# A change to a kernel

A Trainium2 kernel in raw Bass. Each change is traced through the code before it is run; then its result is given, and at the end why.

## The inputs

From the reference program:

~~~python
D_MODEL = 1024
BATCH = 1
SEQ = 256
DEPTH = 2
CONV_CH = 512
CONV_WIDTH = 31
RET_HEADS = 4
RET_DK = 128
RET_DV = 256
RET_CHUNK = 128
RET_ROPE_BASE = 10000.0
NSA_HEADS = 8
NSA_GROUPS = 2
NSA_HPG = NSA_HEADS // NSA_GROUPS
NSA_DH = 64
NSA_N_BRANCH = 3
CMP_BLOCK = 32
CMP_STRIDE = 16
CMP_HIDDEN = 256
SEL_BLOCK = 64
SEL_TOPK = 16
SEL_QBLOCK = 64
WINDOW = 512
WIN_QBLOCK = 128
ROPE_THETA = 500000.0
ROT_DIM = NSA_DH // 4
N_EXPERTS = 64
N_EXPERT_GROUPS = 8
TOPK_GROUPS = 4
TOPK = 8
D_EXPERT = 256
D_SHARED = 256
ROUTED_SCALE = 2.5
MOE_TOKEN_BLOCK = 128
N_BRANCHES = 3
DN_ALPHA = (2.0 * DEPTH) ** 0.25
DN_BETA = (8.0 * DEPTH) ** -0.25
LN_EPS = 1e-5
NEG = -1e30
D_IN = sum(IN_WIDTHS)
kernel_name = "hybrid_conv_retnet_nsa_moe_deepnorm"
~~~

The reference program's inputs, by name, type and shape:

~~~text
x: float32 [1, 256, 1024]
positions: int32 [1, 256]
w_in: float32 [2, 1024, 8472]
conv_dw: float32 [2, 31, 512]
conv_db: float32 [2, 512]
conv_ln_g: float32 [2, 512]
conv_ln_b: float32 [2, 512]
conv_w_pw: float32 [2, 512, 1024]
ret_w_o: float32 [2, 1024, 1024]
nsa_pe_k: float32 [2, 32, 64]
nsa_w1_k: float32 [2, 2048, 256]
nsa_w2_k: float32 [2, 256, 64]
nsa_pe_v: float32 [2, 32, 64]
nsa_w1_v: float32 [2, 2048, 256]
nsa_w2_v: float32 [2, 256, 64]
nsa_w_o: float32 [2, 512, 1024]
w_out: float32 [2, 1024, 1024]
ln1_g: float32 [2, 1024]
ln1_b: float32 [2, 1024]
router_w: float32 [2, 1024, 64]
router_b: float32 [2, 64]
moe_w1: float32 [2, 64, 1024, 256]
moe_w3: float32 [2, 64, 1024, 256]
moe_w2: float32 [2, 64, 256, 1024]
shared_w1: float32 [2, 1024, 256]
shared_w3: float32 [2, 1024, 256]
shared_w2: float32 [2, 256, 1024]
ln2_g: float32 [2, 1024]
ln2_b: float32 [2, 1024]
~~~

## The kernel

This version passes the check below. Parts that the changes do not touch are left out, as marked.

~~~python
from contextlib import ExitStack
import numpy as np
import concourse.bass as bass
from concourse import mybir
F32 = mybir.dt.float32
I32 = mybir.dt.int32
F32R = mybir.dt.float32r
ALU = mybir.AluOpType
ACT = mybir.ActivationFunctionType
AX = mybir.AxisListType
P = 128
L = 2
T = 256
TT = T // P
D = 1024
KD = D // P
CH = 512
KC = CH // P
TAPS = 31
RH, RDK, RDV = 4, 128, 256
NH, NG, DH = 8, 2, 64
HPG = NH // NG
CB, CS = 32, 16
NCMP = (T - CB) // CS + 1
CHID = 256
ROT = DH // 4
NE, NEG_, TOPG, TOPK = 64, 8, 4, 8
FE = 256
SCALE_ROUTED = 2.5
ALPHA = (2.0 * L) ** 0.25
EPS = 1e-5
NEG = -1e30
BANK = 512
WIDTHS = (CH, CH, RH * RDK, RH * RDK, RH * RDV, RH * RDV, NH * DH) + (NG * DH,) * 6 + (NH * 3, 3 * D)
(Z_CA, Z_CB, Z_RQ, Z_RK, Z_RV, Z_RG, Z_NQ, Z_KC, Z_VC, Z_KS, Z_VS, Z_KW, Z_VW, Z_NG, Z_MG, D_IN) = \
    [sum(WIDTHS[:i]) for i in range(len(WIDTHS) + 1)]
FULL_BLOCKS = D_IN // BANK
LAST_COLS = D_IN - FULL_BLOCKS * BANK
ITEMS = ["in"] * (FULL_BLOCKS + 1) + ["conv_pw", "ret_o0", "ret_o1", "w1_k", "w1_v",
                                      "nsa_o", "out0", "out1"]
RING = 2
SLOT = KD * BANK
EXPERT = 3 * KD * FE
E_SLOTS = 4
CAP = 64
PAIRS = NE // 2
ROUNDS = T // CAP
MAX_MORE = T * TOPK // CAP
E_ALL = NE + 1
Z0 = RING * SLOT
ARENA = max(Z0 + TT * D_IN, E_SLOTS * EXPERT)
CHAN_ROWS = TAPS + 3
RF = RDK // 2
NF = ROT // 2
FR = RF + NF
CONSTS = {"ident": P, "decay": RH * T, "mask": 2 * P, "cmp_add": TT * NCMP, "cmp_01": TT * NCMP, "freq": FR,
          "before": P, "ones": P, "count": T + CAP}
def shape_constants():
# ... lines 59 to 73 left out
    out["freq"] = np.tile(np.concatenate([ret, nsa])[None], (P, 1))
    out["before"] = (p[:, None] < p[None, :])
    out["ones"] = np.ones((P, P))
    out["count"] = np.tile(np.arange(1, T + CAP + 1)[None], (P, 1))
    return np.concatenate([out[k].reshape(P, n).astype(f) for k, n in CONSTS.items()], 1)
class Counts:
    def __init__(self, engine):
        self.engine = engine
        self.at = {}
    def done(self, ins, sem):
        ins.then_inc(sem, 1)
        self.at[sem.name] = self.at.get(sem.name, 0) + 1
        self.engine.wait_ge(sem, self.at[sem.name])
def build(nc, a, out):
    with ExitStack() as ctx:
        def sb(name, shape, dt=F32):
            return ctx.enter_context(nc.sbuf_tensor(name, shape, dt))
        def sem(name):
            return ctx.enter_context(nc.semaphore(name))
        consts = sb("consts", [P, sum(CONSTS.values())])
        c_at = dict(zip(CONSTS, np.cumsum([0] + list(CONSTS.values())).tolist()))
        def const(name):
            return consts[:, c_at[name]:c_at[name] + CONSTS[name]]
        ident = const("ident")
# ... lines 98 to 106 left out
        yT = sb("yT", [P, KD, T])
# ... lines 108 to 114 left out
        blocks_kv = shared_buf[:, 0:CB * NG * NCMP].rearrange("p (v c g n) -> p v c g n", v=2, c=CB // 2, g=NG)
        u_pad = shared_buf[:, 0:KC * (TAPS - 1 + T)].rearrange("p (k t) -> p k t", k=KC)
        E = sb("E", [P, 2, 4 * T])
        conv_acc = E[:, 0, :].rearrange("p (k t) -> p k t", k=KC)
        PT = sb("PT", [P, 4 * T])
        ret_p = PT[:, 0:2 * 3 * P].rearrange("p (b c) -> p b c", b=2)
        chan = sb("chan", [P, KC, CHAN_ROWS])
        chan_raw = E[0:CHAN_ROWS, 1, 0:CH]
        pe_raw = E[0:CB, 1, CH:CH + 2 * DH].rearrange("p (v d) -> p v d", v=2)
        peT = sb("peT", [DH, 2, CB])
        w2_kv = sb("w2_kv", [P, 2, 2, DH])
        hidT = sb("hidT", [P, 2, 2, NG * NCMP])
        hid = PT[0:NG * NCMP, 0:2 * CHID]
        k_cmp = sb("k_cmp", [NG * NCMP, DH])
        k_cmpT = sb("k_cmpT", [DH, NG * NCMP])
        v_cmp = sb("v_cmp", [NCMP, NG, DH])
        pcT = yT[0:NCMP, :, :].rearrange("p k t -> p (k t)").rearrange("p (t h q) -> p t h q", t=TT, h=NH)
        Ec = sb("Ec", [P, TT, NH, NCMP])
        pos_i = sb("pos_i", [P, TT + 1], I32)
        pos = sb("pos", [P, TT + 1])
        cos = sb("cos", [P, TT + 1, FR])
        sin = sb("sin", [P, TT + 1, FR])
# ... lines 137 to 155 left out
        product = yT[:, 0:2, :].rearrange("p k t -> p (k t)")
        hidden = qkT[:, 0, :, :]
        hiddenT = qkT[:, 1, :, :]
        ps = ctx.enter_context(nc.psum_tensor("ps", [P, 8, BANK], F32))
        def banks(b, n):
            return ps[:, b:b + n, :].rearrange("p b n -> p (b n)")
        pick = E[:, 1, 0:512].rearrange("p (b t a s) -> p b t a s", b=2, t=TT, a=2)
# ... lines 163 to 183 left out
        def lsem(name):
            layer_sems.append(sem(name))
            return layer_sems[-1]
        ring_loaded = [lsem(f"ring_loaded{s}") for s in range(RING)]
        item_done = lsem("item_done")
        chan_loaded, pe_loaded, w2_loaded = lsem("chan_loaded"), lsem("pe_loaded"), lsem("w2_loaded")
        norm_loaded, router_loaded = lsem("norm_loaded"), lsem("router_loaded")
        dve_step, act_step, pool_step = lsem("dve_step"), lsem("act_step"), lsem("pool_step")
# ... lines 192 to 204 left out
        y_taken = lsem("y_taken")
        ret_roped, nsa_roped = lsem("ret_roped"), lsem("nsa_roped")
        qk_turned, qk_ready = lsem("qk_turned"), lsem("qk_ready")
        ret_scores, ret_masked, ret_o, ret_o_copied = \
            lsem("ret_scores"), lsem("ret_masked"), lsem("ret_o"), lsem("ret_o_copied")
        ret_gated, ret_turned, yT_act, yT_dve = \
            lsem("ret_gated"), lsem("ret_turned"), lsem("yT_act"), lsem("yT_dve")
        nq_turned, nq_ready, nk_turned, nk_act, nk_dve = \
            lsem("nq_turned"), lsem("nq_ready"), lsem("nk_turned"), lsem("nk_act"), lsem("nk_dve")
        blocks_ready, hid_ready, hid_turned = lsem("blocks_ready"), lsem("hid_ready"), lsem("hid_turned")
        kv_cmp_done, kv_cmp_ready, k_cmp_turned, k_cmp_ready = \
            lsem("kv_cmp_done"), lsem("kv_cmp_ready"), lsem("k_cmp_turned"), lsem("k_cmp_ready")
        cmp_scores, cmp_shifted, cmp_exp, cmp_p, cmp_turned, cmp_pT, cmp_o = \
            [lsem(f"cmp_{n}") for n in ("scores", "shifted", "exp", "p", "turned", "pT", "o")]
        at_scores, at_masked, at_max, at_exp, at_turned, at_pT, at_o, at_o_taken = \
            [lsem(f"at_{n}") for n in ("scores", "masked", "max", "exp", "turned", "pT", "o", "o_taken")]
        nsa_ready, nsa_turned, nsa_oT = lsem("nsa_ready"), lsem("nsa_turned"), lsem("nsa_oT")
        m_ready, m_turned, mT_act, mT_dve = lsem("m_ready"), lsem("m_turned"), lsem("mT_act"), lsem("mT_dve")
        x1_ready, x1_turned, x1T_act, x1T_dve = \
            lsem("x1_ready"), lsem("x1_turned"), lsem("x1T_act"), lsem("x1T_dve")
        out_done = lsem("out_done")
        router_done, score_ready = lsem("router_done"), lsem("score_ready")
        up_loaded = [lsem(f"up_loaded{s}") for s in range(E_SLOTS)]
        down_loaded = [lsem(f"down_loaded{s}") for s in range(E_SLOTS)]
        up_done = lsem("up_done")
        silu_done = lsem("silu_done")
# ... lines 231 to 252 left out
        at = {name: n for n, name in enumerate(ITEMS)}
        def ring_slot(item):
            return ring[:, item % RING, :]
        w_up = [arena[:, s * 2 * KD * FE:(s + 1) * 2 * KD * FE].rearrange("p (w k f) -> p w k f", w=2, k=KD)
# ... lines 257 to 259 left out
        m_buf = z[:, :, 0:D]
        ret_out = z[:, :, Z_RQ:Z_RQ + RH * RDV]
        nsa_out = z[:, :, Z_NQ:Z_NQ + NH * DH]
        def up_loads(p, m, b):
            return 16 * p + 8 * (1 + b - slot_of(m, b)) + 32
        def down_loads(p, m, b):
            return 8 * p + 4 * (1 + b - slot_of(m, b)) + 16
        def slot_of(m, b):
            return (1 + 2 * m + b) % E_SLOTS
        def pipeline(eng, step):
            def peeled(p):
                step(p, p % 4, lambda d: 0 <= p + d < PAIRS)
            for p in range(2):
                peeled(p)
            with eng.Fori(0, (PAIRS - 4) // 4) as i:
                for j in range(4):
                    step(4 * i + (2 + j), (2 + j) % 4, lambda d: True)
            for p in range(PAIRS - 2, PAIRS + 1):
                peeled(p)
        def further_rounds(eng, step):
            wanted = eng.value_load(listed[0:1, 0:1], min_val=0, max_val=MAX_MORE)
            with eng.Fori(0, MAX_MORE // 8) as a:
                with eng.If(wanted > a * 8):
                    with eng.Fori(0, 2) as i:
                        for m in range(2):
                            with eng.If(wanted > a * 8 + i * 4 + 2 * m):
                                step(a * 4 + i * 2 + (PAIRS + m), m)
        def round_expert(eng, p, b):
            return eng.value_load(listed[0:1, bass.ds(2 * p + (1 + b - 2 * PAIRS), 1)], min_val=0, max_val=NE - 1)
        def round_start(eng, p, b):
            return eng.value_load(listed[0:1, bass.ds(2 * p + (1 + b - 2 * PAIRS + MAX_MORE), 1)], min_val=CAP, max_val=T)
        UNITS = [(br, tt, g) for br in range(2) for tt in range(TT) for g in range(NG)]
        def layer_end(eng, l):
            eng.sem_inc(engine_at_end, 1)
            eng.wait_ge(layer_open, l + 2)
            eng.sem_inc(layer_entered, 1)
        block = ctx.enter_context(nc.Block())
        @block.sync
        def _(sp):
# ... lines 299 to 301 left out
            with sp.Fori(0, L) as l:
# ... lines 303 to 312 left out
                with sp.Fori(0, (FULL_BLOCKS - 2) // 2) as i:
                    for j in range(2):
                        sp.wait_ge(item_done, 2 * i + j + 1)
                        sp.sem_inc(wait_passed, 1)
                        sp.dma_start(ring_slot(j).rearrange("p (k n) -> p k n", k=KD),
# ... lines 318 to 336 left out
                for n in range(FULL_BLOCKS, len(ITEMS)):
# ... lines 338 to 340 left out
                    sp.dma_start(ring_slot(n)[0:parts, 0:k * cols].rearrange("p (k n) -> p k n", k=k), src) \
                        .then_inc(ring_loaded[n % RING], 16)
                def load_up(v, s, w1=None, w3=None):
                    for i, w in enumerate((w1, w3) if w1 is not None else (moe_w1[l, v - 1], moe_w3[l, v - 1])):
                        sp.dma_start(w_up[s][:, i, :, :], w).then_inc(up_loaded[s], 16)
                def load_down(v, s, w2=None):
                    sp.dma_start(w_down[s], w2 if w2 is not None else moe_w2[l, v - 1]).then_inc(down_loaded[s], 16)
                def load_ahead(p, m):
                    sp.wait_ge(pair_up, p + 1)
                    sp.sem_inc(wait_passed, 1)
                    for b in range(2):
                        load_up(2 * p + (5 + b), (2 * m + 5 + b) % E_SLOTS)
                    sp.wait_ge(pair_used, p + 1)
                    sp.sem_inc(wait_passed, 1)
                    for b in range(2):
                        load_down(2 * p + (3 + b), (2 * m + 3 + b) % E_SLOTS)
# ... lines 357 to 374 left out
                def load_more(p, m):
                    sp.wait_ge(pair_up, p - 1)
                    sp.sem_inc(wait_passed, 1)
                    experts = [round_expert(sp, p, b) for b in range(2)]
                    for b in range(2):
                        load_up(None, slot_of(m, b), moe_w1[l, experts[b]], moe_w3[l, experts[b]])
                    sp.wait_ge(pair_used, p)
                    sp.sem_inc(wait_passed, 1)
                    for b in range(2):
                        load_down(None, slot_of(m, b), moe_w2[l, experts[b]])
# ... lines 385 to 404 left out
        def _(pe):
            def turn_model(src, banks_at, ready=None):
                for t in range(TT):
                    if ready:
                        ready(t)
                    for k in range(KD):
                        last = pe.transpose(ps[:, banks_at + k // 2, (k % 2 * TT + t) * P:(k % 2 * TT + t + 1) * P],
                                            src[:, t, k::KD], ident)
                return last
            def item_ready(n):
                pe.wait_ge(ring_loaded[n % RING], 16 * (n // RING + 1))
            def project(n, pair):
                cols = BANK if n != FULL_BLOCKS else LAST_COLS
                w = ring_slot(n)[:, 0:KD * cols].rearrange("p (k n) -> p k n", k=KD)
                for t in range(TT):
                    for k in range(KD):
                        last = pe.matmul(ps[:, 2 * pair + t, 0:cols], xT[:, k, t * P:(t + 1) * P], w[:, k, :],
                                         start=(k == 0), stop=(k == KD - 1))
                last.then_inc(item_done, 1)
            def full_output(act, k_chunks, half, n, tile_done=None):
                item_ready(n)
                w = ring_slot(n)[:, 0:k_chunks * BANK].rearrange("p (k n) -> p k n", k=k_chunks)
                for t in range(TT):
                    for k in range(k_chunks):
                        last = pe.matmul(ps[:, 2 * t + half, :], act[:, k, t * P:(t + 1) * P], w[:, k, :],
                                         start=(k == 0), stop=(k == k_chunks - 1))
                    if tile_done:
                        last.then_inc(tile_done, 1)
                return last
            def wide_output(act, n):
                item_ready(n)
                w = ring_slot(n).rearrange("p (k n) -> p k n", k=KC)
                for t in range(TT):
                    for h in range(2):
                        for k in range(KC):
                            last = pe.matmul(ps[:, 2 * t + h, :], act[:, k, t * P:(t + 1) * P],
                                             w[:, k, h * BANK:(h + 1) * BANK], start=(k == 0), stop=(k == KC - 1))
                return last
            pe.wait_ge(boot, 32)
            pe.wait_ge(layer_open, 1)
            with pe.Fori(0, L) as l:
                turn_model(x, 4).then_inc(x_turned, 1)
                pe.wait_ge(xT_act, 1)
                pe.wait_ge(xT_dve, 1)
                def start_block(n):
                    item_ready(n)
                    if n >= 2:
                        pe.wait_ge(z_written, n - 1)
                    project(n, n % 2)
# ... lines 454 to 499 left out
                pe.wait_ge(z_written, FULL_BLOCKS + 1)
                wide_output(yT, at["conv_pw"]).then_inc(item_done, 1)
                def ret_score(h):
                    pe.wait_ge(qk_ready, h + 1)
                    if h >= 2:
                        pe.wait_ge(ret_masked, h - 1)
                    pe.matmul(ps[:, 4 + h % 2, 0:T], qkT[:, h, 1, 0:P], qkT[:, h, 0, :], start=True, stop=True)
                    pe.matmul(ps[:, 4 + h % 2, T:T + P], qkT[:, h, 1, P:T], qkT[:, h, 0, P:T],
                              start=True, stop=True).then_inc(ret_scores, 1)
                def ret_values(h):
                    pe.wait_ge(ret_masked, h + 1)
                    if h >= 2:
                        pe.wait_ge(ret_o_copied, h - 1)
                    o = ps[:, 6 + h % 2, :]
                    v = [z[:, t, Z_RV + h * RDV:Z_RV + (h + 1) * RDV] for t in range(TT)]
                    pe.matmul(o[:, 0:RDV], ret_p[:, h % 2, 0:P], v[0], start=True, stop=True)
                    pe.matmul(o[:, RDV:2 * RDV], ret_p[:, h % 2, P:2 * P], v[0], start=True, stop=False)
                    pe.matmul(o[:, RDV:2 * RDV], ret_p[:, h % 2, 2 * P:3 * P], v[1], start=False, stop=True) \
                        .then_inc(ret_o, 1)
                ret_score(0)
                for h in range(RH):
# ... lines 521 to 526 left out
                pe.wait_ge(yT_dve, 1)
                pe.wait_ge(y_taken, 1)
                full_output(yT, KD, 0, at["ret_o0"]).then_inc(item_done, 1)
                full_output(yT, KD, 1, at["ret_o1"]).then_inc(item_done, 1)
                pe.wait_ge(nsa_roped, 1)
                for t in range(TT):
# ... lines 533 to 544 left out
                def scores(u):
                    br, t, g = UNITS[u]
                    keys = (t + 1) * P
                    if u >= 2:
                        pe.wait_ge(at_masked, u - 1)
                    for h in range(HPG):
                        c = h * keys
                        last = pe.matmul(ps[:, 2 * (u % 2) + c // BANK, c % BANK:c % BANK + keys],
                                         nqT[:, t, g * HPG + h, :], nkT[:, br, g, 0:keys], start=True, stop=True)
                    last.then_inc(at_scores, 1)
                def turn_probs(u):
                    br, t, g = UNITS[u]
                    pe.wait_ge(at_exp, u + 1)
                    if u >= 1:
                        pe.wait_ge(at_pT, u)
                    e = E[:, u % 2, 0:HPG * (t + 1) * P].rearrange("p (h k) -> p h k", h=HPG)
                    for kc in range(t + 1):
                        for h in range(HPG):
                            last = pe.transpose(ps[:, 4 + kc, h * P:(h + 1) * P], e[:, h, kc * P:(kc + 1) * P], ident)
                    last.then_inc(at_turned, 1)
                def values(u):
                    br, t, g = UNITS[u]
                    pe.wait_ge(at_pT, u + 1)
                    if u >= 2:
                        pe.wait_ge(at_o_taken, u - 1)
                    off = (Z_VS, Z_VW)[br] + g * DH
                    for h in range(HPG):
                        for kc in range(t + 1):
                            last = pe.matmul(ps[:, 6 + u % 2, h * DH:(h + 1) * DH],
                                             PT[:, (kc * HPG + h) * P:(kc * HPG + h + 1) * P],
                                             z[:, kc, off:off + DH], start=(kc == 0), stop=(kc == t))
                    last.then_inc(at_o, 1)
                pe.wait_ge(nk_act, 2)
                pe.wait_ge(y_taken, 2)
                scores(0)
                scores(1)
                pe.wait_ge(nk_dve, 2)
                for u in range(len(UNITS)):
                    turn_probs(u)
                    if u + 2 < len(UNITS):
                        scores(u + 2)
                    values(u)
                pe.wait_ge(blocks_ready, 16)
                pe.wait_ge(at_o_taken, len(UNITS))
                for v, name in enumerate("kv"):
                    n = at[f"w1_{name}"]
                    item_ready(n)
                    w = ring_slot(n).rearrange("p (c h) -> p c h", c=CB // 2)
                    for c in range(CB // 2):
                        last = pe.matmul(ps[0:NG * NCMP, 6, v * CHID:(v + 1) * CHID], blocks_kv[:, v, c, :, :], w[:, c, :],
                                         start=(c == 0), stop=(c == CB // 2 - 1))
                    last.then_inc(item_done, 1)
                pe.wait_ge(hid_ready, 1)
                for v in range(2):
                    for half in range(2):
                        c = v * CHID + half * P
                        last = pe.transpose(ps[:, 7, (2 * v + half) * 32:(2 * v + half) * 32 + NG * NCMP],
                                            hid[:, c:c + P], ident[0:NG * NCMP, 0:NG * NCMP])
                last.then_inc(hid_turned, 1)
                pe.wait_ge(hid_ready, 2)
                pe.wait_ge(w2_loaded, 32)
                for half in range(2):
                    pe.matmul(ps[0:NG * NCMP, 4, 0:DH], hidT[:, 0, half, :], w2_kv[:, 0, half, :],
                              start=(half == 0), stop=(half == 1))
                for g in range(NG):
                    for half in range(2):
                        last = pe.matmul(ps[0:NCMP, 5, g * DH:(g + 1) * DH],
                                         hidT[:, 1, half, g * NCMP:(g + 1) * NCMP], w2_kv[:, 1, half, :],
                                         start=(half == 0), stop=(half == 1))
# ... lines 614 to 635 left out
                                         start=True, stop=True)
                last.then_inc(cmp_o, 1)
                pe.wait_ge(nsa_ready, 1)
                for k in range(KC):
                    for t in range(TT):
                        last = pe.transpose(ps[:, 4 + k // 2, (k % 2 * TT + t) * P:(k % 2 * TT + t + 1) * P],
                                            z[:, t, Z_NQ + k:Z_NQ + NH * DH:KC], ident)
                last.then_inc(nsa_turned, 1)
                pe.wait_ge(nsa_oT, 1)
                wide_output(yT, at["nsa_o"]).then_inc(item_done, 1)
                pe.wait_ge(m_ready, 1)
                turn_model(m_buf, 4).then_inc(m_turned, 1)
                pe.wait_ge(mT_act, 1)
                pe.wait_ge(mT_dve, 1)
                for h in range(2):
                    full_output(xT, KD, h, at[f"out{h}"], out_done)
                turn_model(x, 4, lambda t: pe.wait_ge(x1_ready, t + 1)).then_inc(x1_turned, 1)
                pe.wait_ge(x1T_act, 1)
                pe.wait_ge(x1T_dve, 1)
# ... lines 655 to 660 left out
                def up(s, t):
                    w13 = w_up[s].rearrange("p w k f -> p k w f")
                    for k in range(KD):
                        last = pe.matmul(ps[:, 4 + t, :], xT[:, k, t * P:(t + 1) * P], w13[:, k, :, :],
                                         start=(k == 0), stop=(k == KD - 1))
                    last.then_inc(up_done, 1)
                def turn_hidden():
                    for j in range(2):
                        for t in range(TT):
                            last = pe.transpose(ps[:, 6, (j * TT + t) * P:(j * TT + t + 1) * P],
                                                hidden[:, t, j::2], ident)
                    last.then_inc(hidden_turned, 1)
# ... lines 673 to 694 left out
                last.then_inc(pair_used, 1)
                def turn_picks(q, m, experts=None):
                    pe.wait_ge(pick_ready, q + 1)
                    for t in range(TT):
# ... lines 699 to 709 left out
                def gather(q, m):
                    pe.wait_ge(pickT_ready, q + 1)
                    for k in range(KD):
                        for t in range(TT):
                            last = pe.matmul(ps[:, 4 + k // 4, (k % 4) * P:(k % 4 + 1) * P], x[:, t, k::KD],
                                             pick[:, m % 2, t, :, :], start=(t == 0), stop=(t == TT - 1))
                    last.then_inc(gathered, 1)
                def pair_up_products(m):
                    for k in range(KD):
                        for b in range(2):
                            w13 = w_up[slot_of(m, b)].rearrange("p w k f -> p k w f")
                            last = pe.matmul(ps[b * CAP:(b + 1) * CAP, 6, :], xg[:, m % 2, k, b * CAP:(b + 1) * CAP],
                                             w13[:, k, :, :], start=(k == 0), stop=(k == KD - 1))
                    last.then_inc(pair_up, 1)
                def turn_pair_hidden():
                    for j in range(2):
                        last = pe.transpose(ps[:, 6, j * P:(j + 1) * P], h_pair[:, j::2], ident)
                    last.then_inc(h_turned, 1)
                def pair_down(m, h):
                    for j in range(2):
                        for b in range(2):
                            last = pe.matmul(ps[b * CAP:(b + 1) * CAP, 7, :], hT[:, m % 2, j, b * CAP:(b + 1) * CAP],
                                             w_down[slot_of(m, b)][:, j, h * BANK:(h + 1) * BANK],
                                             start=(j == 0), stop=(j == 1))
                    return last
                def scatter(m, h):
                    for t in range(TT):
                        for part in range(2):
                            last = pe.matmul(ps[:, 2 * t + h, :], pickT[:, m, t * P:(t + 1) * P], y_slots[:, part, :],
                                             start=False, stop=True, skip_group_check=True)
                    return last
# ... lines 741 to 799 left out
        def _(act):
            act.wait_ge(layer_open, 1)
            with act.Fori(0, L) as l:
                c = Counts(act)
                def copy(dst, src, signal=act_step):
                    c.done(act.activation(dst, src, ACT.Copy), signal)
                xT_flat = xT[:, :, :].rearrange("p k t -> p (k t)")
# ... lines 807 to 809 left out
                def z_block(n):
                    cols = BANK if n != FULL_BLOCKS else LAST_COLS
                    act.wait_ge(item_done, n + 1)
                    pair = 2 * (n % 2)
                    copy(z[:, :, n * BANK:n * BANK + cols], ps[:, pair:pair + 2, 0:cols], z_written)
# ... lines 815 to 830 left out
                with act.Fori(0, (FULL_BLOCKS - 4) // 2) as i:
                    for j in range(2):
                        act.wait_ge(item_done, 2 * i + j + 5)
                        act.activation(z[:, :, bass.ds(i * (2 * BANK) + (j + 4) * BANK, BANK)],
                                       ps[:, 2 * j:2 * j + 2, :], ACT.Copy).then_inc(z_written, 1)
# ... lines 836 to 838 left out
                def root(n, first=0):
                    act.wait_ge(var_ready, c.at.get(std_ready.name, 0) + 1)
                    c.done(act.activation(rstd[:, first:n], rstd[:, first:n], ACT.Sqrt), std_ready)
                for h in range(RH):
# ... lines 843 to 853 left out
                for h in range(RH):
                    act.wait_ge(ret_o, h + 1)
                    copy(ret_out[:, :, h * RDV:(h + 1) * RDV],
                         ps[:, 6 + h % 2, :].rearrange("p (t v) -> p t v", t=TT), ret_o_copied)
# ... lines 858 to 870 left out
                def exps(u):
                    br, t, g = UNITS[u]
                    keys = (t + 1) * P
                    act.wait_ge(at_max, u + 1)
                    for h in range(HPG):
                        e = E[:, u % 2, h * keys:(h + 1) * keys]
                        c.done(act.activation(e, e, ACT.Exp, bias=negmax[:, (u % 2) * HPG + h:(u % 2) * HPG + h + 1],
                                              accum_out=den[:, u, h:h + 1]), at_exp if h == HPG - 1 else act_step)
                def probs(u):
                    n = HPG * (UNITS[u][1] + 1) * P
                    act.wait_ge(at_turned, u + 1)
                    if u >= 1:
                        act.wait_ge(at_o, u)
                    copy(PT[:, 0:n], banks(4, 2)[:, 0:n], at_pT)
                exps(0)
                exps(1)
                for u in range(len(UNITS)):
                    probs(u)
                    if u + 2 < len(UNITS):
                        exps(u + 2)
                act.wait_ge(item_done, at["w1_v"] + 1)
                c.done(act.activation(hid, ps[0:NG * NCMP, 6, :], ACT.Silu), hid_ready)
                act.wait_ge(hid_turned, 1)
                copy(hidT[:, :, :, :], ps[:, 7, 0:4 * 32].rearrange("p (v h n) -> p v h n", v=2, h=2)[:, :, :, 0:NG * NCMP],
                     hid_ready)
                act.wait_ge(k_cmp_turned, 1)
                copy(k_cmpT[:, :], ps[0:DH, 6, 0:NG * NCMP], k_cmp_ready)
                act.wait_ge(cmp_shifted, 1)
                c.done(act.activation(Ec[:, :, :, :], Ec[:, :, :, :], ACT.Exp), cmp_exp)
                act.wait_ge(cmp_turned, 1)
                for t in range(TT):
                    copy(pcT[:, t, :, :].rearrange("p h q -> p (h q)"), banks(2 * t, 2)[0:NCMP, :], cmp_pT)
                act.wait_ge(nsa_turned, 1)
                copy(yT_flat[:, 0:2 * BANK], banks(4, 2), nsa_oT)
# ... lines 905 to 912 left out
                def silu(t):
                    act.activation(silu_a[:, t, :], ps[:, 4 + t, 0:FE], ACT.Silu).then_inc(silu_done, 1)
                def copy_hidden():
                    act.activation(hiddenT.rearrange("p j t -> p (j t)"), ps[:, 6, :], ACT.Copy) \
                        .then_inc(hiddenT_ready, 1)
# ... lines 918 to 922 left out
                def copy_gathered(q, m):
                    act.wait_ge(gathered, q + 1)
                    act.activation(xg[:, m % 2, :, :].rearrange("p k s -> p (k s)"), banks(4, 2), ACT.Copy) \
                        .then_inc(xg_ready, 1)
                def pair_silu_of(p):
                    act.wait_ge(pair_up, p + 1)
                    act.activation(silu_pair, ps[:, 6, 0:FE], ACT.Silu).then_inc(pair_silu, 1)
                def gated_output(m, h, signal):
                    g = (m - 1) % 4
                    act.activation(y_slots[:, 0, :], ps[:, 7, :], ACT.Copy, scale=slot_gate[:, g:g + 1]) \
                        .then_inc(signal, 1)
                def pair_step(p, m, has):
                    if has(-1):
                        act.wait_ge(y0_done, p)
                        gated_output(m, 0, y0_part)
                    if has(0):
                        pair_silu_of(p)
                    if has(-1):
                        act.wait_ge(pair_used, p + 1)
                        gated_output(m, 1, y1_part)
                    if has(1):
                        copy_gathered(p + 1, (m + 1) % 4)
                copy_gathered(0, 0)
                pipeline(act, pair_step)
                def pair_round(p, m):
                    copy_gathered(p, m)
                    pair_silu_of(p)
                    act.wait_ge(y0_done, p + 1)
                    gated_output(m + 1, 0, y0_part)
                    act.wait_ge(pair_used, p + 2)
                    gated_output(m + 1, 1, y1_part)
# ... lines 954 to 958 left out
        def _(dve):
            dve.wait_ge(layer_open, 1)
            with dve.Fori(0, L) as l:
                c = Counts(dve)
                def do(ins, signal=dve_step):
                    c.done(ins, signal)
                def tt(dst, in0, in1, op, signal=dve_step):
                    do(dve.tensor_tensor(dst, in0, in1, op), signal)
                def rope(x1, x2, co, si, tmp, signal=dve_step):
                    tt(tmp[0], x1, co, ALU.mult)
                    tt(tmp[1], x2, si, ALU.mult)
                    tt(tmp[2], x2, co, ALU.mult)
                    tt(tmp[3], x1, si, ALU.mult)
                    tt(x1, tmp[0], tmp[1], ALU.subtract)
                    tt(x2, tmp[2], tmp[3], ALU.add, signal)
                def mean_rstd(n, first=0):
                    do(dve.tensor_scalar(rstd[:, first:n], mv[:, first:n, 1], EPS, None, ALU.add), var_ready)
                    dve.wait_ge(std_ready, c.at[var_ready.name])
                    do(dve.reciprocal(rstd[:, first:n], rstd[:, first:n]))
                xT_flat = xT[:, :, :].rearrange("p k t -> p (k t)")
# ... lines 979 to 1004 left out
                for k in range(KC):
                    dve.tensor_scalar(conv_acc[:, k, :], u_pad[:, k, 0:T], chan[:, k, 0:1], chan[:, k, TAPS:TAPS + 1],
                                      ALU.mult, ALU.add).then_inc(conv_tap, 1)
                with dve.Fori(0, (TAPS - 1) // 2) as i:
                    for j in range(2):
# ... lines 1010 to 1033 left out
                             nsa_roped if (t, off) == (TT - 1, Z_KW) else dve_step)
                dve.wait_ge(conv_back, 1)
                for t in range(TT):
                    do(dve.bn_stats(stats[:, t, :], ps[:, 4 + t, :]))
                    do(dve.bn_aggr(mv[:, t, :], stats[:, t, :]))
                mean_rstd(TT)
                for t in range(TT):
                    do(dve.tensor_scalar(z[:, t, Z_CA:Z_CA + CH], ps[:, 4 + t, :], mv[:, t, 0:1], rstd[:, t:t + 1],
                                         ALU.subtract, ALU.mult), conv_normed if t == TT - 1 else dve_step)
                def merge(branch, signal):
                    for t in range(TT):
                        gate = z[:, t, Z_MG + branch * D:Z_MG + (branch + 1) * D]
                        last = t == TT - 1
                        if branch == 0:
                            tt(m_buf[:, t, :], gate, banks(2 * t, 2), ALU.mult, y_taken if last else dve_step)
                        else:
                            tt(E[:, t, :], gate, banks(2 * t, 2), ALU.mult, y_taken if last else dve_step)
                    if branch:
                        tt(m_buf, m_buf, E[:, :, :], ALU.add, signal)
                dve.wait_ge(item_done, at["conv_pw"] + 1)
                dve.wait_ge(gates_ready, 1)
                merge(0, None)
                def decay_scores(h):
                    dve.wait_ge(ret_scores, h + 1)
                    if h >= 2:
                        dve.wait_ge(ret_o, h - 1)
                    tt(ret_p[:, h % 2, 0:T], ps[:, 4 + h % 2, 0:T], decay[:, h, :], ALU.mult)
                    tt(ret_p[:, h % 2, T:T + P], ps[:, 4 + h % 2, T:T + P], decay[:, h, 0:P], ALU.mult, ret_masked)
                def norm_heads(first, end, signal):
                    mean_rstd(end * TT, first * TT)
                    dve.wait_ge(ret_gate_ready, 1)
                    for h in range(first, end):
                        for t in range(TT):
                            i = h * TT + t
                            o = ret_out[:, t, h * RDV:(h + 1) * RDV]
                            do(dve.tensor_scalar(o, o, mv[:, i, 0:1], rstd[:, i:i + 1], ALU.subtract, ALU.mult))
                    o = ret_out[:, :, first * RDV:end * RDV]
                    tt(o, o, z[:, :, Z_RG + first * RDV:Z_RG + end * RDV], ALU.mult, signal)
# ... lines 1072 to 1076 left out
                    dve.wait_ge(ret_o_copied, h + 1)
                    for t in range(TT):
                        i = h * TT + t
                        do(dve.bn_stats(stats[:, i, :], ret_out[:, t, h * RDV:(h + 1) * RDV]))
                        do(dve.bn_aggr(mv[:, i, :], stats[:, i, :]))
                    if h % 2:
                        norm_heads(h - 1, h + 1, ret_gated)
                dve.wait_ge(ret_turned, 1)
                do(dve.tensor_copy(yT_flat[:, 2 * BANK:], banks(6, 2)), yT_dve)
                dve.wait_ge(item_done, at["ret_o1"] + 1)
                merge(1, dve_step)
                dve.wait_ge(nk_turned, 1)
                for v in range(2):
                    do(dve.tensor_copy(cT[:, v, :, :].rearrange("p g t -> p (g t)"), ps[0:DH, 6 + v, :]), nk_dve)
                def blocks(v, g):
                    by_stride = cT[:, v, g, :].rearrange("p (m s) -> p s m", s=CS)
                    for c2 in range(CB // CS):
                        for odd in range(2):
                            rows, half = slice(odd * DH, (odd + 1) * DH), CS // 2
                            tt(blocks_kv[rows, v, c2 * half:(c2 + 1) * half, g, :],
                               by_stride[:, odd::2, c2:c2 + NCMP],
                               peT[:, v, c2 * CS + odd:(c2 + 1) * CS:2].unsqueeze(2).to_broadcast([DH, half, NCMP]),
                               ALU.add, blocks_ready)
                def mask_scores(u):
                    br, t, g = UNITS[u]
                    keys = (t + 1) * P
                    dve.wait_ge(at_scores, u + 1)
                    if u >= 2:
                        dve.wait_ge(at_turned, u - 1)
                    e = E[:, u % 2, 0:HPG * keys].rearrange("p (h k) -> p h k", h=HPG)
                    sc = banks(2 * (u % 2), 2)[:, 0:HPG * keys].rearrange("p (h k) -> p h k", h=HPG)
                    mk = mask[:, 2 * P - keys:2 * P].unsqueeze(1).to_broadcast([P, HPG, keys])
                    tt(e, sc, mk, ALU.add, at_masked)
                    do(dve.tensor_reduce(negmax[:, (u % 2) * HPG:(u % 2 + 1) * HPG], e, AX.X, ALU.max, negate=True),
                       at_max)
                def add_output(u):
                    br, t, g = UNITS[u]
                    dve.wait_ge(at_o, u + 1)
                    w = coef[:, 0:HPG]
                    do(dve.reciprocal(w, den[:, u, :]))
                    tt(w, w, gate3[:, t, g * HPG:(g + 1) * HPG, br + 1], ALU.mult)
                    o = nsa_out[:, t, g * HPG * DH:(g + 1) * HPG * DH]
                    dst = product[:, 0:HPG * DH] if br else o
                    tt(dst.rearrange("p (h d) -> p h d", h=HPG), ps[:, 6 + u % 2, 0:HPG * DH].rearrange("p (h d) -> p h d", h=HPG),
                       w.unsqueeze(2).to_broadcast([P, HPG, DH]), ALU.mult, at_o_taken)
                    if br:
                        tt(o, o, dst, ALU.add)
# ... lines 1124 to 1150 left out
                       cmp_p if t == TT - 1 else dve_step)
                do(dve.reciprocal(coef[:, :], coef[:, :]))
                tt(coef[:, :].rearrange("p (t h) -> p t h", t=TT), coef[:, :].rearrange("p (t h) -> p t h", t=TT),
                   gate3[:, :, :, 0], ALU.mult)
                dve.wait_ge(cmp_o, 1)
                for t in range(TT):
                    tt(product.rearrange("p (h d) -> p h d", h=NH), ps[:, 6 + t, :].rearrange("p (h d) -> p h d", h=NH),
                       coef[:, t * NH:(t + 1) * NH].unsqueeze(2).to_broadcast([P, NH, DH]), ALU.mult)
                    tt(nsa_out[:, t, :], nsa_out[:, t, :], product, ALU.add, nsa_ready if t == TT - 1 else dve_step)
                dve.wait_ge(item_done, at["nsa_o"] + 1)
                merge(2, m_ready)
                dve.wait_ge(m_turned, 1)
                do(dve.tensor_copy(xT_flat[:, 2 * BANK:], banks(6, 2)), mT_dve)
                def residual_norm(which, signal, ready=None):
                    for h in range(2):
                        for t in range(TT):
                            if ready:
                                ready(h, t)
                            half = x[:, t, h * BANK:(h + 1) * BANK]
                            do(dve.scalar_tensor_tensor(out=half, in0=half, scalar=ALPHA, in1=ps[:, 2 * t + h, :],
                                                        op0=ALU.mult, op1=ALU.add))
                            do(dve.bn_stats(stats[:, 2 * t + h, :], half))
                    for t in range(TT):
                        do(dve.bn_aggr(mv[:, t, :], stats[:, 2 * t:2 * t + 2, :].rearrange("p a b -> p (a b)")))
                    mean_rstd(TT)
                    for t in range(TT):
                        do(dve.scalar_tensor_tensor(out=x[:, t, :], in0=x[:, t, :], scalar=mv[:, t, 0:1],
                                                    in1=norm[:, 2 * which, :], op0=ALU.subtract, op1=ALU.mult))
                        do(dve.scalar_tensor_tensor(out=x[:, t, :], in0=x[:, t, :], scalar=rstd[:, t:t + 1],
                                                    in1=norm[:, 2 * which + 1, :], op0=ALU.mult, op1=ALU.add), signal)
                dve.wait_ge(norm_loaded, 64)
                residual_norm(0, x1_ready, lambda h, t: dve.wait_ge(out_done, 2 * h + t + 1))
                dve.wait_ge(x1_turned, 1)
                do(dve.tensor_copy(xT_flat[:, 2 * BANK:], banks(6, 2)), x1T_dve)
# ... lines 1185 to 1249 left out
                def make_picks(q, m):
                    shape = [P, TT, 2, CAP]
                    at_e = place[:, :, bass.ds(2 * q, 2)].unsqueeze(3).to_broadcast(shape)
                    dve.tensor_tensor(pick[:, m % 2, :, :, :], slots.unsqueeze(1).unsqueeze(1).to_broadcast(shape), at_e,
                                      ALU.is_equal).then_inc(pick_ready, 1)
                def copy_picks(q, m):
                    dve.wait_ge(pick_turned, q + 1)
                    for b in range(2):
                        rows = slice(b * CAP, (b + 1) * CAP)
                        dve.tensor_copy(slot_gate[rows, m:m + 1], ps[rows, 4, T + b:T + b + 1])
                    dve.tensor_copy(pickT[:, m, :], ps[:, 4, 0:T]).then_inc(pickT_ready, 1)
                def pair_hidden(p):
                    dve.wait_ge(pair_silu, p + 1)
                    dve.tensor_tensor(h_pair, ps[:, 6, FE:2 * FE], silu_pair, ALU.mult).then_inc(h_ready, 1)
                def copy_hidden(p, m):
                    dve.wait_ge(h_turned, p + 1)
                    dve.tensor_copy(hT[:, m % 2, :, :].rearrange("p j s -> p (j s)"), ps[:, 6, 0:2 * P]) \
                        .then_inc(hT_ready, 1)
                def output_rest(m, h, signal):
                    g = (m - 1) % 4
                    dve.scalar_tensor_tensor(out=y_slots[:, 1, :], in0=ps[:, 7, :], scalar=slot_gate[:, g:g + 1],
                                             in1=y_slots[:, 0, :].bitcast(F32), op0=ALU.mult, op1=ALU.subtract) \
                        .then_inc(signal, 1)
# ... lines 1273 to 1314 left out
_INS = ["x", "positions", "w_in", "conv_dw", "conv_db", "conv_ln_g", "conv_ln_b", "conv_w_pw", "ret_w_o",
# ... lines 1316 to 1318 left out
def kernel(**inputs):
# ... lines 1320 to 1325 left out
    for name in _INS + ["consts"]:
        v = _np.ascontiguousarray(shape_constants() if name == "consts" else inputs[name])
        arrays[f"in_{name}_dram"] = v
        args[name] = nc.dram_tensor(f"in_{name}_dram", v.shape, _mybir.dt.from_np(v.dtype), kind="ExternalInput").ap()
    out = nc.dram_tensor("out_0_dram", (1, T, D), _mybir.dt.float32, kind="ExternalOutput").ap()
# ... lines 1331 to 1334 left out
~~~

## The check

Each version is built for the chip and then run in the instruction-level simulator with its race detector on. The run must end, and the outputs must be finite and agree with the reference within bounds. A version can fail by a data race, a semaphore race, a deadlock, NaN or inf, wrong values, a read of memory that it has not written, or a refusal by the build. The simulator fills memory that was never written with NaN and refuses most reads of bytes that still belong to an earlier tile.

## Change 1, to the kernel above

~~~diff
--- before.py
+++ after.py
@@ -124,7 +124,7 @@
         peT = sb("peT", [DH, 2, CB])
         w2_kv = sb("w2_kv", [P, 2, 2, DH])
         hidT = sb("hidT", [P, 2, 2, NG * NCMP])
-        hid = PT[0:NG * NCMP, 0:2 * CHID]
+        hid = PT[:, 0:CHID]
         k_cmp = sb("k_cmp", [NG * NCMP, DH])
         k_cmpT = sb("k_cmpT", [DH, NG * NCMP])
         v_cmp = sb("v_cmp", [NCMP, NG, DH])
@@ -211,13 +211,15 @@
             lsem("ret_gated"), lsem("ret_turned"), lsem("yT_act"), lsem("yT_dve")
         nq_turned, nq_ready, nk_turned, nk_act, nk_dve = \
             lsem("nq_turned"), lsem("nq_ready"), lsem("nk_turned"), lsem("nk_act"), lsem("nk_dve")
-        blocks_ready, hid_ready, hid_turned = lsem("blocks_ready"), lsem("hid_ready"), lsem("hid_turned")
+        blocks_ready, hid_done, hid_ready, hid_turned = \
+            [lsem(n) for n in ("blocks_ready", "hid_done", "hid_ready", "hid_turned")]
         kv_cmp_done, kv_cmp_ready, k_cmp_turned, k_cmp_ready = \
             lsem("kv_cmp_done"), lsem("kv_cmp_ready"), lsem("k_cmp_turned"), lsem("k_cmp_ready")
         cmp_scores, cmp_shifted, cmp_exp, cmp_p, cmp_turned, cmp_pT, cmp_o = \
             [lsem(f"cmp_{n}") for n in ("scores", "shifted", "exp", "p", "turned", "pT", "o")]
         at_scores, at_masked, at_max, at_exp, at_turned, at_pT, at_o, at_o_taken = \
             [lsem(f"at_{n}") for n in ("scores", "masked", "max", "exp", "turned", "pT", "o", "o_taken")]
+        nsa_bank = lsem("nsa_bank")
         nsa_ready, nsa_turned, nsa_oT = lsem("nsa_ready"), lsem("nsa_turned"), lsem("nsa_oT")
         m_ready, m_turned, mT_act, mT_dve = lsem("m_ready"), lsem("m_turned"), lsem("mT_act"), lsem("mT_dve")
         x1_ready, x1_turned, x1T_act, x1T_dve = \
@@ -431,7 +433,7 @@
                     if tile_done:
                         last.then_inc(tile_done, 1)
                 return last
-            def wide_output(act, n):
+            def wide_output(act, n, bank_done=None):
                 item_ready(n)
                 w = ring_slot(n).rearrange("p (k n) -> p k n", k=KC)
                 for t in range(TT):
@@ -439,6 +441,8 @@
                         for k in range(KC):
                             last = pe.matmul(ps[:, 2 * t + h, :], act[:, k, t * P:(t + 1) * P],
                                              w[:, k, h * BANK:(h + 1) * BANK], start=(k == 0), stop=(k == KC - 1))
+                        if bank_done:
+                            last.then_inc(bank_done, 1)
                 return last
             pe.wait_ge(boot, 32)
             pe.wait_ge(layer_open, 1)
@@ -586,22 +590,24 @@
                     values(u)
                 pe.wait_ge(blocks_ready, 16)
                 pe.wait_ge(at_o_taken, len(UNITS))
-                for v, name in enumerate("kv"):
-                    n = at[f"w1_{name}"]
-                    item_ready(n)
-                    w = ring_slot(n).rearrange("p (c h) -> p c h", c=CB // 2)
-                    for c in range(CB // 2):
-                        last = pe.matmul(ps[0:NG * NCMP, 6, v * CHID:(v + 1) * CHID], blocks_kv[:, v, c, :, :], w[:, c, :],
+                w = [ring_slot(at[f"w1_{v}"]).rearrange("p (c h) -> p c h", c=CB // 2) for v in "kv"]
+                for v in "kv":
+                    item_ready(at[f"w1_{v}"])
+                for c in range(CB // 2):
+                    for v in range(2):
+                        last = pe.matmul(ps[v * 64:v * 64 + NG * NCMP, 6, 0:CHID], blocks_kv[:, v, c, :, :], w[v][:, c, :],
                                          start=(c == 0), stop=(c == CB // 2 - 1))
-                    last.then_inc(item_done, 1)
-                pe.wait_ge(hid_ready, 1)
+                last.then_inc(hid_done, 1)
+                pe.wait_ge(hid_done, 1)
+                pe.sem_inc(item_done, 2)
+                pe.wait_ge(hid_ready, 2)
                 for v in range(2):
+                    rows = slice(v * 64, v * 64 + NG * NCMP)
                     for half in range(2):
-                        c = v * CHID + half * P
-                        last = pe.transpose(ps[:, 7, (2 * v + half) * 32:(2 * v + half) * 32 + NG * NCMP],
-                                            hid[:, c:c + P], ident[0:NG * NCMP, 0:NG * NCMP])
+                        last = pe.transpose(ps[:, 6 + v, half * 32:half * 32 + NG * NCMP],
+                                            hid[rows, half * P:(half + 1) * P], ident[rows, rows])
                 last.then_inc(hid_turned, 1)
-                pe.wait_ge(hid_ready, 2)
+                pe.wait_ge(hid_ready, 4)
                 pe.wait_ge(w2_loaded, 32)
                 for half in range(2):
                     pe.matmul(ps[0:NG * NCMP, 4, 0:DH], hidT[:, 0, half, :], w2_kv[:, 0, half, :],
@@ -642,7 +648,9 @@
                                             z[:, t, Z_NQ + k:Z_NQ + NH * DH:KC], ident)
                 last.then_inc(nsa_turned, 1)
                 pe.wait_ge(nsa_oT, 1)
-                wide_output(yT, at["nsa_o"]).then_inc(item_done, 1)
+                wide_output(yT, at["nsa_o"], nsa_bank)
+                pe.wait_ge(nsa_bank, 2 * TT)
+                pe.sem_inc(item_done, 1)
                 pe.wait_ge(m_ready, 1)
                 turn_model(m_buf, 4).then_inc(m_turned, 1)
                 pe.wait_ge(mT_act, 1)
@@ -888,11 +896,14 @@
                     probs(u)
                     if u + 2 < len(UNITS):
                         exps(u + 2)
-                act.wait_ge(item_done, at["w1_v"] + 1)
-                c.done(act.activation(hid, ps[0:NG * NCMP, 6, :], ACT.Silu), hid_ready)
+                act.wait_ge(hid_done, 1)
+                for v in range(2):
+                    rows = slice(v * 64, v * 64 + NG * NCMP)
+                    c.done(act.activation(hid[rows, :], ps[rows, 6, 0:CHID], ACT.Silu), hid_ready)
                 act.wait_ge(hid_turned, 1)
-                copy(hidT[:, :, :, :], ps[:, 7, 0:4 * 32].rearrange("p (v h n) -> p v h n", v=2, h=2)[:, :, :, 0:NG * NCMP],
-                     hid_ready)
+                for v in range(2):
+                    copy(hidT[:, v, :, :], ps[:, 6 + v, 0:2 * 32].rearrange("p (h n) -> p h n", h=2)[:, :, 0:NG * NCMP],
+                         hid_ready)
                 act.wait_ge(k_cmp_turned, 1)
                 copy(k_cmpT[:, :], ps[0:DH, 6, 0:NG * NCMP], k_cmp_ready)
                 act.wait_ge(cmp_shifted, 1)
@@ -1040,19 +1051,20 @@
                 for t in range(TT):
                     do(dve.tensor_scalar(z[:, t, Z_CA:Z_CA + CH], ps[:, 4 + t, :], mv[:, t, 0:1], rstd[:, t:t + 1],
                                          ALU.subtract, ALU.mult), conv_normed if t == TT - 1 else dve_step)
-                def merge(branch, signal):
-                    for t in range(TT):
-                        gate = z[:, t, Z_MG + branch * D:Z_MG + (branch + 1) * D]
-                        last = t == TT - 1
-                        if branch == 0:
-                            tt(m_buf[:, t, :], gate, banks(2 * t, 2), ALU.mult, y_taken if last else dve_step)
-                        else:
-                            tt(E[:, t, :], gate, banks(2 * t, 2), ALU.mult, y_taken if last else dve_step)
-                    if branch:
-                        tt(m_buf, m_buf, E[:, :, :], ALU.add, signal)
+                def merge(branch, signal, ready):
+                    order = [(h, t) for h in range(2) for t in range(TT)]
+                    for h, t in order if branch < 2 else sorted(order, key=lambda b: b[1]):
+                        ready(h, t)
+                        last = (h, t) == (1, TT - 1)
+                        cols = slice(h * BANK, (h + 1) * BANK)
+                        gate = z[:, t, Z_MG + branch * D + h * BANK:Z_MG + branch * D + (h + 1) * BANK]
+                        product = m_buf[:, t, cols] if branch == 0 else E[:, t, cols]
+                        tt(product, gate, ps[:, 2 * t + h, :], ALU.mult, y_taken if last else dve_step)
+                        if branch:
+                            tt(m_buf[:, t, cols], m_buf[:, t, cols], product, ALU.add, signal if last else dve_step)
                 dve.wait_ge(item_done, at["conv_pw"] + 1)
                 dve.wait_ge(gates_ready, 1)
-                merge(0, None)
+                merge(0, None, lambda h, t: None)
                 def decay_scores(h):
                     dve.wait_ge(ret_scores, h + 1)
                     if h >= 2:
@@ -1083,8 +1095,7 @@
                         norm_heads(h - 1, h + 1, ret_gated)
                 dve.wait_ge(ret_turned, 1)
                 do(dve.tensor_copy(yT_flat[:, 2 * BANK:], banks(6, 2)), yT_dve)
-                dve.wait_ge(item_done, at["ret_o1"] + 1)
-                merge(1, dve_step)
+                merge(1, dve_step, lambda h, t: dve.wait_ge(item_done, at[f"ret_o{h}"] + 1))
                 dve.wait_ge(nk_turned, 1)
                 for v in range(2):
                     do(dve.tensor_copy(cT[:, v, :, :].rearrange("p g t -> p (g t)"), ps[0:DH, 6 + v, :]), nk_dve)
@@ -1157,8 +1168,7 @@
                     tt(product.rearrange("p (h d) -> p h d", h=NH), ps[:, 6 + t, :].rearrange("p (h d) -> p h d", h=NH),
                        coef[:, t * NH:(t + 1) * NH].unsqueeze(2).to_broadcast([P, NH, DH]), ALU.mult)
                     tt(nsa_out[:, t, :], nsa_out[:, t, :], product, ALU.add, nsa_ready if t == TT - 1 else dve_step)
-                dve.wait_ge(item_done, at["nsa_o"] + 1)
-                merge(2, m_ready)
+                merge(2, m_ready, lambda h, t: dve.wait_ge(nsa_bank, 2 * t + h + 1))
                 dve.wait_ge(m_turned, 1)
                 do(dve.tensor_copy(xT_flat[:, 2 * BANK:], banks(6, 2)), mT_dve)
                 def residual_norm(which, signal, ready=None):
~~~

### Trace

1. Hunks in order.
- `hid` becomes `PT[:, 0:CHID]`, 128 rows by 256 columns, instead of 30 rows by 512.
- New layer semaphores `hid_done` and `nsa_bank`.
- `wide_output` takes `bank_done` and increments it after each (t, h) bank.
- PE hidden product: c outer, v inner; outputs `ps[0:30, 6, 0:256]` and `ps[64:94, 6, 0:256]`; `hid_done`, then `sem_inc(item_done, 2)`.
- PE hidden transposes go to banks 6 and 7 at columns 0 and 32; waits on `hid_ready` become 2 and 4.
- The `nsa_o` call uses `nsa_bank`; `item_done` comes from `sem_inc`.
- ACT: two Silus by rows, two copies into `hidT`.
- DVE: `merge` works by 512-column bank with a `ready` callback; branch 1 waits per `ret_o` item, branch 2 per bank.

2. Constants. NCMP = (256-32)//16+1 = 15, so NG*NCMP = 30. D_IN = 8472, FULL_BLOCKS = 16, LAST_COLS = 280. Items: conv_pw 17, ret_o0 18, ret_o1 19, w1_k 20, w1_v 21, nsa_o 22, out0 23, out1 24.

3. Can PE now hang by wanting both w1 items at once? Item 20 uses ring slot 0 and item 21 slot 1. `item_ready` waits for 16*(20//2+1) = 176 on `ring_loaded[0]` and 176 on `ring_loaded[1]`. With RING = 2, those slots are freed by items 18 and 19, both finished earlier on PE. SP's exact wait for these items is in left-out lines, but slot reuse requires only item_done 19 and 20. Neither load needs item 20 complete, so there is no cycle.

4. Interleaved groups in bank 6. At c=0, v=0 starts on rows 0-29 (quadrant 0), then v=1 starts on rows 64-93 (quadrant 2). Does the second start clear the first group's bits? The Trainium skill's PSUM page says a start clears bits in the bank only across the quadrants written, and that groups in different quadrants are independent. At c=7 both accumulate; at c=15 both stop. The existing `pair_up_products` interleaves two such groups in bank 6 at rows 0 and 64 without skipping the group check. Both products use all 128 contraction rows, so this is one row tile with two column tiles, which may share a bank.

5. Bank 6 and 7 before these writes: `pe.wait_ge(at_o_taken, len(UNITS))` reaches 8 only after DVE has read the last values output, u=7 in bank 7 and u=6 in bank 6. Both are free.

6. `hid_done`. It rides on the c=15, v=1 matmul. The tensor engine page states that matmuls finish in program order, so the v=0 rows are finished too. A bare `pe.sem_inc` could fire while the matmul runs, but `pe.wait_ge(hid_done, 1)` stands before it. `item_done` goes 20 to 22. Reuse of slot 0 by item 22 needs 21, and slot 1 by item 23 needs 22; both hold, with both ring slots fully read. The older completion increments up to 20 were already observed, because PE passed `y_taken` 2, which DVE gives only after waiting for 20. The `sem_inc` therefore cannot overtake one.

7. ACT. `hid[rows, :]` for v=0 covers PT[0:30, 0:256]; for v=1 PT[64:94, 0:256]. The PSUM sources are the same rows, columns 0:256, all written. The start partitions 0 and 64 match between input and output. PT's last reader was `values(7)` on PE, issued and completed before the hidden products. `hid_ready` becomes 1, then 2.

8. PE transposes. For v=1 the input is hid[64:94, 0:128] and identity is ident[64:94, 64:94], a true 30x30 identity on the same partitions. Output is [128, 30]. The v=1 pair uses row tile 64 while the v=0 pair uses row tile 0. Could these collide in a bank? The PSUM page warns that two row tiles in one bank and quadrant collide. Here v=0 writes bank 6 and v=1 writes bank 7, so no bank is shared. Bank 6 still held the Silu inputs, but `pe.wait_ge(hid_ready, 2)` is met only after both Silus completed.

9. ACT copies: `ps[:, 6 + v, 0:64]` viewed as [128, 2, 32], cut to 30, matches `hidT[:, v]` of [128, 2, 30]; columns 30-31 are not read. `hid_turned` comes from the last transpose, which finishes last. `hid_ready` reaches 3, then 4, and PE waits for 4 before reading `hidT`. The later `k_cmp` transpose into bank 6 is read at `ps[0:DH, 6, 0:30]`; PE has passed `hid_ready` 4 by then, so the copies out of banks 6 and 7 are over. Its own lines are left out.

10. `merge(0)`. Order (h,t): (0,0), (0,1), (1,0), (1,1). It waits for item_done 18 beforehand, reads banks 0, 2, 1, 3, and gives `y_taken` once, at (1,1). Each earlier `tt` is waited for by `Counts.done`, so all banks are read when PE proceeds to ret_o0. `signal=None` is never used with branch 0. The local name `product` shadows the outer yT view only inside `merge`; `add_output` still sees the outer one.

11. `merge(1)`. h=0 waits for item_done 19, when `full_output(..., 0, ...)` has filled banks 0 and 2. PE may meanwhile write banks 1 and 3 for ret_o1. DVE reads 0 and 2 first, so banks differ. h=1 waits for 20. Does the earlier start expose E? E holds `conv_acc`, `chan_raw` and `pe_raw` earlier. PE issues ret_o0 and ret_o1 back to back, with only `item_ready` between, so any PE read of E ordered before 20 is ordered before 19 as well. Nothing in the printed ACT work reads E in that gap. `y_taken` reaches 2 at the product for bank 3, with banks 0, 2, 1 already read; PE's `scores(0)` waits for it. E's next writer is `mask_scores`, on DVE after the waited additions.

12. `merge(2)`. The list sorted by t gives (0,0), (1,0), (0,1), (1,1), waiting for nsa_bank 1, 2, 3, 4. PE's order is t=0 h=0, t=0 h=1, t=1 h=0, t=1 h=1, incrementing in exactly that order: banks 0, 1, 2, 3. A first trip reads bank 0 while PE writes bank 1; the last reads bank 3 after the fourth increment. Gate slices are 512 wide at 5400+2048+h*512, ending at most at 8472. `last` matches the final trip, so `m_ready` comes once, after all m_buf additions. DVE writes E and z[:, :, 0:1024], while PE reads yT and the ring: disjoint.

13. Lost wait: DVE no longer waits for item_done 23. The value is still produced, after `pe.wait_ge(nsa_bank, 4)`, and slot 1 reuse by out1 needs it. PE performs it before its layer end. Both new semaphores come from `lsem`, so they enter `layer_sems` and start each layer with the rest.

14. `sem_inc(item_done, 2)` is a sequencer update by 2, while other visible uses add 1. The Trainium skill gives 1 as the compute increment, and does not describe this call's amount argument. This remains a small residual risk; the DMA side already adds 16 through the same kind of counter.

15. Weighing. The riskiest new access is the pair of transposes from row tiles 0 and 64 following the Silu reads of bank 6; `pe.wait_ge(hid_ready, 2)` and the separate banks `6 + v` close it. The early bank reads in `merge` are closed by `nsa_bank` and the per-item waits. Shapes, identities and counts agree. The forecast is a pass, with leftover doubt on unseen users of these semaphores and the increment of 2.

Verdict before the run: it passes the check (chance of passing: 87 in 100).

### Result

The version passed the check.

## Why change 1 passed

A near version failed with a data race:

~~~text
PsumBankConflict: PSUM bank conflict (core 0): PE WRITE(ps) and the earlier PE WRITE(ps) both use PSUM bank 7, partitions 0-31, and nothing orders them: the earlier instruction is PE instruction #612 and engine PE is only synchronized with PE instructions through #610. PSUM collision: two Tensor Engine matmuls from different row tiles (stationary operands at SBUF partitions 0 and 64, tiling mode 32x128) write the same PSUM bank quadrant (partitions 0-127 and 0-127) without ordering. The PE array runs different row tiles of one tiling mode concurrently; on trn2 this is NRT error 1004 (PSUM_COLLISION) at 4 or more fp32 columns per matmul and silently wrong sums at 1-2 columns.
[cut]
~~~

From that version to this one:

~~~diff
--- before.py
+++ after.py
@@ -605,8 +605,8 @@
                     rows = slice(v * 64, v * 64 + NG * NCMP)
                     for half in range(2):
-                        last = pe.transpose(ps[:, 7, (2 * v + half) * 32:(2 * v + half) * 32 + NG * NCMP],
+                        last = pe.transpose(ps[:, 6 + v, half * 32:half * 32 + NG * NCMP],
                                             hid[rows, half * P:(half + 1) * P], ident[rows, rows])
                 last.then_inc(hid_turned, 1)
-                pe.wait_ge(hid_ready, 3)
+                pe.wait_ge(hid_ready, 4)
                 pe.wait_ge(w2_loaded, 32)
                 for half in range(2):
@@ -902,6 +902,7 @@
                     c.done(act.activation(hid[rows, :], ps[rows, 6, 0:CHID], ACT.Silu), hid_ready)
                 act.wait_ge(hid_turned, 1)
-                copy(hidT[:, :, :, :], ps[:, 7, 0:4 * 32].rearrange("p (v h n) -> p v h n", v=2, h=2)[:, :, :, 0:NG * NCMP],
-                     hid_ready)
+                for v in range(2):
+                    copy(hidT[:, v, :, :], ps[:, 6 + v, 0:2 * 32].rearrange("p (h n) -> p h n", h=2)[:, :, 0:NG * NCMP],
+                         hid_ready)
                 act.wait_ge(k_cmp_turned, 1)
                 copy(k_cmpT[:, :], ps[0:DH, 6, 0:NG * NCMP], k_cmp_ready)
~~~

The easiest place to break was the hidden transposes. `hid[rows, half * P:(half + 1) * P]` starts at partition 0 for v=0 and 64 for v=1, with `ident[rows, rows]` beside it. Both v write all 128 output partitions, 30 fp32 columns at a time.

`ps[:, 6 + v, half * 32:half * 32 + NG * NCMP]` keeps it right: row tile 0 writes bank 6, row tile 64 writes bank 7. The near version wrote both v to `ps[:, 7, ...]`. Its message names two PE writes to bank 7 from stationary partitions 0 and 64, unordered, tiling mode 32x128. Disjoint columns did not help. Only the destination changed there; ACT's single copy became two, so the wait rose from 3 to 4. Bank 6 also held the Silu inputs, and `pe.wait_ge(hid_ready, 2)` orders both Silu reads before the new writes.

The rule is stated by the message and by the Trainium skill's PSUM page: different row tiles may not write one bank × quadrant at the same time, and software must order them. Matmul program order alone does not. Before the change, both v read `hid[:, c:c + P]` from partition 0, hence one row tile, so sharing bank 7 was safe. On a chip (not run here) the near version's collision would be error 1004, as message and page agree.

The trace in hindsight. The forecast was right. Step 8 decided it: it asked about row tiles 0 and 64 in one bank and closed on banks 6 and 7.

Step 13 is false where it says "slot 1 reuse by out1 needs it": out1 is item 24, and 24 % 2 = 0, so it reuses slot 0, which nsa_o (item 22) held; the count needed is still 23. The conclusion stands.

The pass settles step 14's doubt for the build and simulator: `pe.sem_inc(item_done, 2)` is accepted. It settles nothing about the chip.

Steps 3 and 13 leaned on left-out loader lines, step 9 on the left-out `k_cmp` transpose, and step 11 on the printed ACT work alone.

To carry over. When a change moves part of a PE operand to another start partition, compare the row tiles of neighbouring matmuls or transposes and check that different row tiles do not write the same PSUM bank and quadrant unordered, even at disjoint columns.
